# Decode attention reworked: value products with probabilities stationary, a 0/1 selection matmul, and scores and page loads moved one sample ahead

A Trainium2 kernel in raw Bass, reviewed for correctness before it was run.

## The reference

~~~python
import math
import jax, jax.numpy as jnp
from jax import lax
import numpy as np
D_MODEL = 1024
BATCH = 1
SEQ = 512
DEPTH = 2
DEC_BATCH = 8
DEC_SEQ = 8
PAST_LEN = 1024
PAGE_SIZE = 128
N_A = DEPTH // 2
N_B = DEPTH - N_A
A_HEADS = 8
A_DK = 128
A_DV = 128
A_QK = A_HEADS * A_DK
A_VD = A_HEADS * A_DV
QKV_W = 2 * A_QK + A_VD
A_IN = QKV_W + A_VD + 2 * A_HEADS
A_CONV = 4
A_CHUNK = 64
B_HEADS = 8
B_DH = 64
B_VD = 2 * B_DH
B_QD = 2 * B_HEADS * B_DH
B_KVD = B_QD + B_HEADS * B_VD
ROPE_THETA = 10000.0
Q_BLOCK = 128
D_FF = 2816
F_CONV = 3
EPS = 1e-6
kernel_name = 'yoco_gdn_diffattn_convffn_step'
def rmsnorm(x, g):
    xf = x.astype(jnp.float32)
    y = xf * lax.rsqrt(jnp.mean(xf * xf, axis=-1, keepdims=True) + EPS)
    return (y * g.astype(jnp.float32)).astype(x.dtype)
def l2norm(x):
    xf = x.astype(jnp.float32)
    return xf * lax.rsqrt(jnp.sum(xf * xf, axis=-1, keepdims=True) + EPS)
def causal_dwconv(x, state, w):
    K = w.shape[0]
    L = x.shape[1]
    xx = jnp.concatenate([state.astype(x.dtype), x], axis=1)
    y = xx[:, 0:L] * w[0]
    for i in range(1, K):
        y = y + xx[:, i:i + L] * w[i]
    return y, xx[:, -(K - 1):]
def rope(x, pos):
    half = x.shape[-1] // 2
    inv = 1.0 / (ROPE_THETA ** (jnp.arange(half, dtype=jnp.float32) / half))
    ang = pos.astype(jnp.float32)[:, None] * inv[None, :]
    cos = jnp.cos(ang)[None, :, None, :]
    sin = jnp.sin(ang)[None, :, None, :]
    xf = x.astype(jnp.float32)
    x1, x2 = xf[..., :half], xf[..., half:]
    return jnp.concatenate([x1 * cos - x2 * sin, x2 * cos + x1 * sin], axis=-1).astype(x.dtype)
def gated_delta_chunked(q, k, v, g, beta, S0):
    B, L, H, DK = q.shape
    DV = v.shape[-1]
    C = math.gcd(L, A_CHUNK)
    N = L // C
    def to_chunks(t):
        t = t.reshape((B, N, C, H) + t.shape[3:])
        return jnp.moveaxis(t, (1, 3), (0, 2))
    qc, kc, vc, gc, bc = (to_chunks(t) for t in (q, k, v, g, beta))
    gcum = jnp.cumsum(gc, axis=-1)
    tril = jnp.tril(jnp.ones((C, C), dtype=bool))
    strict = jnp.tril(jnp.ones((C, C), dtype=bool), -1)
    eye = jnp.eye(C, dtype=jnp.float32)
    def step(S, inp):
        qi, ki, vi, gi, bi = inp
        diff = gi[..., :, None] - gi[..., None, :]
        decay = jnp.exp(jnp.where(tril, diff, -jnp.inf))
        kb = ki * bi[..., None]
        lmat = jnp.where(strict, jnp.einsum('bhid,bhjd->bhij', kb, ki) * decay, 0.0)
        rhs = jnp.concatenate([vi * bi[..., None], kb * jnp.exp(gi)[..., None]], axis=-1)
        sol = lax.linalg.triangular_solve(lmat + eye, rhs, left_side=True, lower=True,
                                          unit_diagonal=True)
        u, w = sol[..., :DV], sol[..., DV:]
        v_new = u - jnp.einsum('bhck,bhkv->bhcv', w, S)
        attn = jnp.einsum('bhid,bhjd->bhij', qi, ki) * decay
        o = (jnp.einsum('bhck,bhkv->bhcv', qi * jnp.exp(gi)[..., None], S)
             + jnp.einsum('bhij,bhjv->bhiv', attn, v_new))
        g_last = gi[..., -1]
        S = (S * jnp.exp(g_last)[..., None, None]
             + jnp.einsum('bhck,bhcv->bhkv', ki * jnp.exp(g_last[..., None] - gi)[..., None], v_new))
        return S, o
    S, o = lax.scan(step, S0, (qc, kc, vc, gcum, bc))
    o = jnp.moveaxis(o, (0, 2), (1, 3)).reshape(B, L, H, DV)
    return o, S
def gdn_mixer(h, delta0, conv0, w_in, conv_w, A_log, dt_bias, o_gain, w_out):
    B, L, _ = h.shape
    proj = h @ w_in
    qkv = proj[..., :QKV_W]
    z = proj[..., QKV_W:QKV_W + A_VD]
    b_raw = proj[..., QKV_W + A_VD:QKV_W + A_VD + A_HEADS]
    a_raw = proj[..., QKV_W + A_VD + A_HEADS:]
    qkv, conv_new = causal_dwconv(qkv, conv0, conv_w)
    qkv = jax.nn.silu(qkv)
    q = l2norm(qkv[..., :A_QK].reshape(B, L, A_HEADS, A_DK)) * (A_DK ** -0.5)
    k = l2norm(qkv[..., A_QK:2 * A_QK].reshape(B, L, A_HEADS, A_DK))
    v = qkv[..., 2 * A_QK:].reshape(B, L, A_HEADS, A_DV).astype(jnp.float32)
    beta = jax.nn.sigmoid(b_raw.astype(jnp.float32))
    g = -jnp.exp(A_log.astype(jnp.float32)) * jax.nn.softplus(
        a_raw.astype(jnp.float32) + dt_bias.astype(jnp.float32))
    o, S = gated_delta_chunked(q, k, v, g, beta, delta0.astype(jnp.float32))
    o = rmsnorm(o, o_gain) * jax.nn.silu(z.reshape(B, L, A_HEADS, A_DV).astype(jnp.float32))
    y = o.reshape(B, L, A_VD).astype(h.dtype) @ w_out
    return y, S.astype(h.dtype), conv_new
def conv_ffn(h, conv0, w_up, conv_w, w_down):
    up = h @ w_up
    gate, val = up[..., :D_FF], up[..., D_FF:]
    gate, conv_new = causal_dwconv(gate, conv0, conv_w)
    return (jax.nn.silu(gate) * val) @ w_down, conv_new
def shared_kv(h, pos, kv_norm, w_kv):
    B, L, _ = h.shape
    kv = rmsnorm(h, kv_norm) @ w_kv
    k = rope(kv[..., :B_QD].reshape(B, L, 2 * B_HEADS, B_DH), pos)
    v = kv[..., B_QD:].reshape(B, L, B_HEADS, B_VD)
    return k, v
def diff_attention(q, k, v, q_pos, k_pos, lam):
    B, Lq = q.shape[:2]
    QB = math.gcd(Lq, Q_BLOCK)
    nb = Lq // QB
    qb = q.reshape(B, nb, QB, 2 * B_HEADS, B_DH).swapaxes(0, 1)
    pb = q_pos.reshape(nb, QB)
    scale = B_DH ** -0.5
    def block(args):
        qi, pi = args
        s = jnp.einsum('bqhd,bkhd->bhqk', qi, k).astype(jnp.float32) * scale
        s = jnp.where(k_pos[None, None, None, :] <= pi[None, None, :, None], s, -jnp.inf)
        p = jax.nn.softmax(s, axis=-1).reshape(B, B_HEADS, 2, QB, s.shape[-1])
        a = p[:, :, 0] - lam * p[:, :, 1]
        return jnp.einsum('bhqk,bkhe->bqhe', a.astype(v.dtype), v)
    o = lax.map(block, (qb, pb))
    return o.swapaxes(0, 1).reshape(B, Lq, B_HEADS, B_VD)
def diff_layer(h, k_all, v_all, q_pos, k_pos, w_q, lam_vecs, subln, w_out, lam_init):
    B, L, _ = h.shape
    q = rope((h @ w_q).reshape(B, L, 2 * B_HEADS, B_DH), q_pos)
    lv = lam_vecs.astype(jnp.float32)
    lam = jnp.exp(jnp.sum(lv[0] * lv[1])) - jnp.exp(jnp.sum(lv[2] * lv[3])) + lam_init
    o = diff_attention(q, k_all, v_all, q_pos, k_pos, lam)
    o = rmsnorm(o, subln) * (1.0 - lam_init)
    return o.reshape(B, L, B_HEADS * B_VD) @ w_out
def _trunk(x, pos, delta0, dconv0, fconv0, past_k, past_v, p):
    h = x
    deltas, dconvs, fconvs = [], [], []
    k_new = v_new = k_all = v_all = k_pos = None
    for l in range(DEPTH):
        if l < N_A:
            y, S, c = gdn_mixer(rmsnorm(h, p['a_norm'][l]), delta0[l], dconv0[l], p['a_w_in'][l],
                                p['a_conv_w'][l], p['a_A_log'][l], p['a_dt_bias'][l],
                                p['a_o_gain'][l], p['a_w_out'][l])
            h = h + y
            deltas.append(S)
            dconvs.append(c)
        else:
            if l == N_A:
                k_new, v_new = shared_kv(h, pos, p['kv_norm'], p['w_kv'])
                if past_k is None:
                    k_all, v_all, k_pos = k_new, v_new, pos
                else:
                    k_all = jnp.concatenate([past_k, k_new.astype(past_k.dtype)], axis=1)
                    v_all = jnp.concatenate([past_v, v_new.astype(past_v.dtype)], axis=1)
                    k_pos = jnp.concatenate([jnp.arange(past_k.shape[1], dtype=jnp.int32), pos])
            j = l - N_A
            lam_init = 0.8 - 0.6 * math.exp(-0.3 * l)
            h = h + diff_layer(rmsnorm(h, p['b_norm'][j]), k_all, v_all, pos, k_pos, p['b_w_q'][j],
                               p['b_lambda'][j], p['b_subln'][j], p['b_w_out'][j], lam_init)
        y, c = conv_ffn(rmsnorm(h, p['f_norm'][l]), fconv0[l], p['f_w_up'][l], p['f_conv_w'][l],
                        p['f_w_down'][l])
        h = h + y
        fconvs.append(c)
    return (rmsnorm(h, p['final_norm']), jnp.stack(deltas), jnp.stack(dconvs), jnp.stack(fconvs),
            k_new, v_new)
def setup_inputs(seed: int = 0) -> dict:
    key = jax.random.key(seed)
    ks = iter(jax.random.split(key, 40))
    f32 = jnp.float32
    def nrm(shape, scale):
        return jax.random.normal(next(ks), shape, f32) * scale
    def gain(shape):
        return 1.0 + nrm(shape, 0.02)
    n_pages = PAST_LEN // PAGE_SIZE
    n_used = DEC_BATCH * n_pages
    n_pool = n_used + max(n_used // 4, 1)
    page_table = jax.random.permutation(next(ks), n_pool)[:n_used].reshape(
        DEC_BATCH, n_pages).astype(jnp.int32)
    A = jax.random.uniform(next(ks), (N_A, A_HEADS), f32, 1.0, 16.0)
    dt = jnp.exp(jax.random.uniform(next(ks), (N_A, A_HEADS), f32, math.log(1e-3), math.log(1e-1)))
    return {
        'x_prompt': nrm((BATCH, SEQ, D_MODEL), 1.0),
        'x_sample': nrm((DEC_BATCH, DEC_SEQ, D_MODEL), 1.0),
        'state_delta': nrm((N_A, DEC_BATCH, A_HEADS, A_DK, A_DV), 0.1),
        'state_dconv': nrm((N_A, DEC_BATCH, A_CONV - 1, QKV_W), 1.0),
        'state_fconv': nrm((DEPTH, DEC_BATCH, F_CONV - 1, D_FF), 1.0),
        'cache_k': nrm((n_pool, PAGE_SIZE, 2 * B_HEADS, B_DH), 1.0),
        'cache_v': nrm((n_pool, PAGE_SIZE, B_HEADS, B_VD), 1.0),
        'page_table': page_table,
        'a_norm': gain((N_A, D_MODEL)),
        'a_w_in': nrm((N_A, D_MODEL, A_IN), D_MODEL ** -0.5),
        'a_conv_w': nrm((N_A, A_CONV, QKV_W), A_CONV ** -0.5),
        'a_A_log': jnp.log(A),
        'a_dt_bias': dt + jnp.log(-jnp.expm1(-dt)),
        'a_o_gain': gain((N_A, A_DV)),
        'a_w_out': nrm((N_A, A_VD, D_MODEL), A_VD ** -0.5),
        'kv_norm': gain((D_MODEL,)),
        'w_kv': nrm((D_MODEL, B_KVD), D_MODEL ** -0.5),
        'b_norm': gain((N_B, D_MODEL)),
        'b_w_q': nrm((N_B, D_MODEL, B_QD), D_MODEL ** -0.5),
        'b_lambda': nrm((N_B, 4, B_DH), 0.1),
        'b_subln': gain((N_B, B_VD)),
        'b_w_out': nrm((N_B, B_HEADS * B_VD, D_MODEL), (B_HEADS * B_VD) ** -0.5),
        'f_norm': gain((DEPTH, D_MODEL)),
        'f_w_up': nrm((DEPTH, D_MODEL, 2 * D_FF), D_MODEL ** -0.5),
        'f_conv_w': nrm((DEPTH, F_CONV, D_FF), F_CONV ** -0.5),
        'f_w_down': nrm((DEPTH, D_FF, D_MODEL), D_FF ** -0.5),
        'final_norm': gain((D_MODEL,)),
    }
def reference(x_prompt, x_sample, state_delta, state_dconv, state_fconv, cache_k, cache_v, page_table,
              a_norm, a_w_in, a_conv_w, a_A_log, a_dt_bias, a_o_gain, a_w_out,
              kv_norm, w_kv, b_norm, b_w_q, b_lambda, b_subln, b_w_out,
              f_norm, f_w_up, f_conv_w, f_w_down, final_norm):
    params = {'a_norm': a_norm, 'a_w_in': a_w_in, 'a_conv_w': a_conv_w, 'a_A_log': a_A_log,
              'a_dt_bias': a_dt_bias, 'a_o_gain': a_o_gain, 'a_w_out': a_w_out,
              'kv_norm': kv_norm, 'w_kv': w_kv, 'b_norm': b_norm, 'b_w_q': b_w_q,
              'b_lambda': b_lambda, 'b_subln': b_subln, 'b_w_out': b_w_out,
              'f_norm': f_norm, 'f_w_up': f_w_up, 'f_conv_w': f_conv_w, 'f_w_down': f_w_down,
              'final_norm': final_norm}
    bp, lp = x_prompt.shape[:2]
    dt = x_prompt.dtype
    pos_p = jnp.arange(lp, dtype=jnp.int32)
    y_prompt, p_delta, p_dconv, p_fconv, p_k, p_v = _trunk(
        x_prompt, pos_p,
        jnp.zeros((N_A, bp, A_HEADS, A_DK, A_DV), dt),
        jnp.zeros((N_A, bp, A_CONV - 1, QKV_W), dt),
        jnp.zeros((DEPTH, bp, F_CONV - 1, D_FF), dt),
        None, None, params)
    bs, ls = x_sample.shape[:2]
    past_len = page_table.shape[1] * cache_k.shape[1]
    past_k = cache_k[page_table].reshape(bs, past_len, 2 * B_HEADS, B_DH)
    past_v = cache_v[page_table].reshape(bs, past_len, B_HEADS, B_VD)
    pos_s = past_len + jnp.arange(ls, dtype=jnp.int32)
    y_sample, s_delta, s_dconv, s_fconv, s_k, s_v = _trunk(
        x_sample, pos_s, state_delta, state_dconv, state_fconv, past_k, past_v, params)
    return (y_prompt, y_sample, p_delta, p_dconv, p_fconv, p_k, p_v,
            s_delta, s_dconv, s_fconv, s_k, s_v)
_drawn_inputs = setup_inputs
def setup_inputs(seed=0):
    import zlib
    import numpy as np
    out = dict(_drawn_inputs(seed))
    spreads = {}
    factors = {'a_o_gain': 3.75, 'kv_norm': 2.85, 'b_norm': 5.566, 'b_subln': 6.295, 'final_norm': 2.79}
    for name, (base, spread) in spreads.items():
        noise = np.random.default_rng([zlib.crc32(name.encode()), seed]).standard_normal(out[name].shape)
        drawn = base * np.exp(spread * noise) if base else spread * noise
        out[name] = __import__('jax').numpy.asarray(drawn.astype(out[name].dtype))
    for name, factor in factors.items():
        out[name] = (out[name] * factor).astype(out[name].dtype)
    return out
~~~

## The kernel before

This version passed the check below.

Parts that the change does not touch are left out, as marked.

~~~python
from contextlib import ExitStack
import concourse.bass as bass
from concourse import mybir
F32 = mybir.dt.float32
FR = mybir.dt.float32r
I32 = mybir.dt.int32
ALU = mybir.AluOpType
ACT = mybir.ActivationFunctionType
AX = mybir.AxisListType
P = 128
D = 1024
KB = D // P
SEQ = 512
NS = 8
TS = 8
ST = NS * TS
T = SEQ + ST
HALF = T // 2
TD = T + ST
NT = SEQ // P
H = 8
QKV = 3 * H * P
NQ = QKV // P
A_IN = QKV + H * P + 2 * H
CA = 4
CF = 3
FF = 2816
NF = FF // P
PAST = 1024
PAGE = 128
NPG = PAST // PAGE
EPS = 1e-6
LAM_INIT = 0.8 - 0.6 * 0.7408182206817179
SA = CA - 1 + TS
SF = CF - 1 + TS
LA = SEQ + CA - 1 + NS * SA
LF = SEQ + CF - 1 + NS * SF
RA = NS * (CA - 1) + CA
RF = NS * (CF - 1) + CF
TA = (NS + 1) * (CA - 1)
TF = (NS + 1) * (CF - 1)
DELTA_LINKS, DELTA_ACT, DELTA_POOL, PROMPT_LINKS = 30, 10, 10, 20
C_ID, C_ONE, C_PROMPT, C_SAMPLE = 0, 128, 256, 768
C_SAME = 1280
C_SEQ16 = 1408
C_CAUSAL = 1424
C_NEW = 1552
C_COS = 2064
C_SIN = 2384
C_MAP = 2704
C_END = 2706
O_BASE = 16512
O_HT = 0
O_ACC = O_HT + KB * T
O_SQ = O_ACC + T
O_RB = O_SQ + T
O_C = O_RB + T
O_SM = O_C + 2720
O_S = O_SM + 1100
O_NT = O_S + H * P
O_W = O_NT + 2 * KB * TD
O_R = O_W + 12288
END = 53144
def yoco_step(nc, io):
# ... lines 65 to 71 left out
    with ctx:
# ... lines 73 to 82 left out
        PS = ctx.enter_context(nc.psum_tensor("PS", [P, 8, 512], F32))
        def sem(name):
            return ctx.enter_context(nc.semaphore(name))
# ... lines 86 to 110 left out
        C = at(O_C, C_END)
        ident, ones = C[:, C_ID:C_ID + P], C[:, C_ONE:C_ONE + P]
        S = at(O_S, H, P)
# ... lines 114 to 163 left out
        X = at(oq, NT + 1, D)
# ... lines 165 to 174 left out
        rowsA = at(o + 4 * LA + NQ * (RA + TA), QKV)
        gB = at(O_NT, 16, 512)
        gA = at(O_NT + 16 * 512, 16, 512)
        assert O_NT + 32 * 512 == oq
        SS = at(O_NT, 4, 16, P)
        woutA = Slots(o, 2, P)
# ... lines 181 to 194 left out
        KT = at(o, H, PAST); woutB = Slots(o, 2, P); o += 8192
        QT = at(o, H, T); oh, oh_f = at_r(o, H, T), as_f(o, H, T); o += H * T
        OT = at(o, H, T); ol = at_r(o, H, T)
        tok = [at(o, 512), at(o + 512, 512)]
        ra, rbb = at(o + 1024, 512), at(o + 1536, 512)
        cosr, sinr = at(o + 2048, NT + 1, 64), at(o + 2368, NT + 1, 64)
        o += H * T
        KTn = at(o, H, ST); o += H * ST
        Vn = at(o, D); o += D
        Kr = at(O_NT + 4608, NPG, D)
        Vr = at(O_NT + 12800, NPG, D)
        o = O_NT
        QZ = at(o, NT, 2, P); o += 1024
        Pm = [at(o + n * 1024, 2, 512) for n in range(2)]; o += 2048
        Am = [at(o + n * 512, 512) for n in range(2)]; o += 1024
        ATm = [at(O_S + n * 512, 512) for n in range(2)]
        om = [at(o + n * P, P) for n in range(2)]; o += 256
        QD = at(O_NT, 1152)
        Pd = at(O_NT + 1152, PAST + ST)
        PTd = at(O_NT + 2304, NPG + 1, P)
        ob = at(O_NT + 2304 + 1152, P)
        sqo, rbo = sq, rb
        ytok = [at(O_R + n * D, D) for n in range(2)]
        ld_c, ld_x, ld_g, ld_ra, ld_sm, ld_ab, ld_pt = (sem(n) for n in (
            "ld_c", "ld_x", "ld_g", "ld_ra", "ld_sm", "ld_ab", "ld_pt"))
        ld_in = [sem(f"ld_in{n}") for n in range(2)]
        ld_wo = [sem(f"ld_wo{n}") for n in range(2)]
        ld_up = [sem(f"ld_up{n}") for n in range(4)]
        ld_dn = [sem(f"ld_dn{n}") for n in range(2)]
        ld_rf = sem("ld_rf")
        PER_WO, PER_UP, PER_DN = 16 * KB // 2, 16 * NF // 2, 16 * KB // 2
        ld_kv = [sem(f"ld_kv{n}") for n in range(2)]
        ld_ss = sem("ld_ss")
        ld_kp = [sem(f"ld_kp{n}") for n in range(NPG)]
        ld_vp = [sem(f"ld_vp{n}") for n in range(NPG)]
        out_s, out_k = sem("out_s"), [sem("out_k0"), sem("out_k1")]
        out_rows = sem("out_rows")
        out_y = [sem("out_y0"), sem("out_y1")]
        ct_done, ct_evac = sem("ct_done"), sem("ct_evac")
# ... lines 234 to 244 left out
        up_pad, up_conv, up_silu, up_act, up_tail = (sem(n) for n in ("up_pad", "up_conv", "up_silu", "up_act", "up_tail"))
        stgA = [sem("stgA0"), sem("stgA1")]
        stgP = [sem("stgP0"), sem("stgP1")]
        gpe = [sem("gpe0"), sem("gpe1")]
        gdv = [sem("gdv0"), sem("gdv1")]
        gac = [sem("gac0"), sem("gac1")]
        gpl = [sem("gpl0"), sem("gpl1")]
        gfree = [sem("gfree0"), sem("gfree1")]
        stgD, stgE, stgF = ([sem(f"stg{c}{g}") for g in range(2)] for c in "DEF")
        s_zero, s_dec, s_prod, s_prod_out, s_upd_mm, s_upd = (sem(n) for n in (
            "s_zero", "s_dec", "s_prod", "s_prod_out", "s_upd_mm", "s_upd"))
        s_gx, s_vexp, s_decay = sem("s_gx"), sem("s_vexp"), sem("s_decay")
        s_out = sem("s_out")
        kv_mm, rope_read, rope_done, v_done, kt_tr, kt_ev = (sem(n) for n in (
            "kv_mm", "rope_read", "rope_done", "v_done", "kt_tr", "kt_ev"))
        lam_v, lam_e, lam_ok = sem("lam_v"), sem("lam_e"), sem("lam_ok")
        pq, psc, pmx, pex, pam, pat, pae, ppv, pov, pot, poe = (sem(n) for n in (
            "pq", "psc", "pmx", "pex", "pam", "pat", "pae", "ppv", "pov", "pot", "poe"))
        k_tr, k_evD, k_evA, d_q, d_sc, d_mx, d_ex, d_pn, d_pt, d_pe, d_pv, d_o = (sem(n) for n in (
            "k_tr", "k_evD", "k_evA", "d_q", "d_sc", "d_mx", "d_ex", "d_pn", "d_pt", "d_pe", "d_pv", "d_o"))
        sl_sq, sl_mm, sl_rb, sl_done = sem("sl_sq"), sem("sl_mm"), sem("sl_rb"), sem("sl_done")
        yt_done, yt_evac = sem("yt_done"), sem("yt_evac")
        B_IN, B_WO, B_DN = 0, [32, 48], [40, 56]
        W_IN, W_WO, W_UP, W_KV = 0, [32, 96], [40, 104], 84
        X_A, X_Z, X_F, X_KV, X_O = 0, 8, [16, 40], 24, 32
        def halves(bank):
            return PS[:, bank:bank + 2, 0:HALF]
        def two(v):
            return v.rearrange("p (a b) -> p a b", a=2)
        def bc(v, n):
            return v.unsqueeze(2).to_broadcast([v.shape[0], v.shape[1], n])
        def bu(v, n):
            return v.unsqueeze(1).to_broadcast([v.shape[0], n, v.shape[1]])
        def u4(v):
            return v.rearrange("p (u c) -> p u c", u=4)
        class Chain:
            def __init__(self, eng, s):
                self.eng, self.s, self.n, self.off = eng, s, 0, 0
            def link(self, ins):
                self.n += 1
                ins.then_inc(self.s, 1)
                self.eng.wait_ge(self.s, self.off + self.n)
            def enter(self, off):
                self.off, self.at = off, self.n
            def leave(self, per, count):
                assert self.n - self.at == per, (self.n - self.at, per)
                self.n, self.off = self.at + per * count, 0
        R_DVE = [1, 3, 4, 5, 6, 7, 8, 9, 10, 11, 12, 14, 16, 17]
        R_ACT = [1, 2, 4, 5, 6, 7, 9, 10, 11, 13, 15, 16]
        R_POOL = [1, 2, 14, 16]
        ROUNDS = 17
# ... lines 296 to 300 left out
        SQK, SQQ, GX = DD, DA, DE
        block = ctx.enter_context(nc.Block())
        @block.sync
        def _(sp):
            for s, n in ((cm_evac, 2), (siluA, 2), (tailA_done, 2), (up_act, 2), (up_tail, 2), (d_o, 1),
                         (psc, 4), (pex, 4), (pam, 4), (pat, 4), (pae, 4), (ppv, 4), (poe, 4)):
                sp.sem_inc(s, n)
            with nc.allow_non_contiguous_dma(reason="small rows"):
                sp.dma_start(C, consts).then_inc(ld_c, 16)
                sp.dma_start(X[:, 0:NT, :], x_prompt[0].rearrange("(t p) d -> p t d", p=P)).then_inc(ld_x, 16)
# ... lines 311 to 326 left out
            def first_two(w, slots, sems):
                for n in range(2):
                    sp.dma_start(slots[n], w[:, :, n * P:(n + 1) * P]).then_inc(sems[n], 16)
            def stream(w, slots, sems, iters, done, base, started=False):
                if not started:
                    first_two(w, slots, sems)
                with sp.Fori(1, iters) as i:
                    for n in range(2):
                        sp.wait_ge(done, base + 2 * i + (n - 1))
                        sp.dma_start(slots[n], w[:, :, bass.ds(2 * P * i + n * P, P)]).then_inc(sems[n], 16)
            stream(w_in, inW.raw, ld_in, 16, w_lo, W_IN)
            sp.wait_ge(tr_evac, 1)
# ... lines 339 to 386 left out
            def out_kv(n):
                c = n % 2
                for t in range(NT + 1):
                    rows = P if t < NT else ST
                    m = 5 * c + t
                    if n < 2:
                        sp.wait_ge(rope_done, m + 1)
                        src, s = tok[m % 2][0:rows, :], out_k[m % 2]
                        kd, sd = p_k, s_k
                    else:
                        sp.wait_ge(v_done, m + 1)
                        src, s = (Vp[:, t, c * 512:(c + 1) * 512] if t < NT else Vn[0:ST, c * 512:(c + 1) * 512]), out_s
                        kd, sd = p_v, s_v
                    dst = (kd[0].rearrange("t h d -> t (h d)")[t * P:(t + 1) * P, c * 512:(c + 1) * 512] if t < NT
                           else sd.rearrange("s t h d -> (s t) (h d)")[:, c * 512:(c + 1) * 512])
                    sp.dma_start(dst, src).then_inc(s, 16)
            for n in range(12):
                if n >= 2:
                    sp.wait_ge(w_lo, W_KV + n - 1)
                sp.dma_start(kvW.raw[n % 2], kvq[n]).then_inc(ld_kv[n % 2], 16)
                if n % 2 and 3 <= n < 11:
                    out_kv((n - 3) // 2)
            sp.wait_ge(kv_mm, 30)
            sp.wait_ge(kt_tr, 20)
            sp.wait_ge(out_k[0], 16 * 5)
            sp.wait_ge(out_k[1], 16 * 5)
            sp.wait_ge(ld_pt, 16)
            def page(cache, ring, s, j, sems, n, free=None, count=None):
                idx = sp.value_load(pages[0:1, n], min_val=0, max_val=cache_k.shape[0] - 1)
                if free is not None:
                    sp.wait_ge(free, count)
                sp.dma_start(ring[:, j, :], cache[bass.ds(idx, 1)].rearrange("a p h d -> p (a h d)")
                             ).then_inc(sems[j], 16)
            for j in range(NPG):
                page(cache_k, Kr, 0, j, ld_kp, slice(j, j + 1))
            for j in range(NPG):
                page(cache_v, Vr, 0, j, ld_vp, slice(j, j + 1))
            with sp.Fori(1, NS) as s:
                for j in range(NPG):
                    page(cache_k, Kr, s, j, ld_kp, bass.ds(NPG * s + j, 1), k_tr, NPG * s + (j + 1 - NPG))
                for j in range(NPG):
                    page(cache_v, Vr, s, j, ld_vp, bass.ds(NPG * s + j, 1), d_pv, s)
            sp.wait_ge(k_tr, NPG * NS)
            sp.wait_ge(d_sc, NS)
            stream(b_w_out[0].rearrange("(k p) n -> p k n", p=P), woutB.raw, ld_wo, 4, w_lo, W_WO[1])
            ffn(1)
            for t in range(NT + 1):
                sp.wait_ge(yt_evac, t + 1)
                rows = P if t < NT else ST
                dst = y_prompt[0, t * P:(t + 1) * P, :] if t < NT else y_sample.rearrange("s t d -> (s t) d")
                sp.dma_start(dst, ytok[t % 2][0:rows, :]).then_inc(out_y[t % 2], 16)
            sp.wait_ge(out_y[0], 16 * 3)
            sp.wait_ge(out_y[1], 16 * 2)
            sp.wait_ge(out_rows, 16 * 6)
            sp.wait_ge(out_s, 16 * 10)
            sp.wait_ge(out_k[0], 16 * 5)
            sp.wait_ge(out_k[1], 16 * 5)
        @block.tensor
        def _(pe):
            def mm(out, lhsT, rhs, start=True, stop=True):
                return nc.tensor.matmul(out, lhsT, rhs, start=start, stop=stop)
            def tr(out, in_, n=P):
                return nc.tensor.transpose(out, in_, ident[0:n, 0:n])
            pe.wait_ge(ld_c, 16)
            pe.wait_ge(ld_g, 16 * 8)
# ... lines 452 to 466 left out
            def mm3(out, wh, wl, h, l, start, stop):
                mm(out, wh, h, start, False)
                mm(out, wh, l, False, False)
                return mm(out, wl, h, False, stop)
            def norm(n, bank, whole=True, tokens=None):
                pe.wait_ge(acc_ready, n + 1)
                for h in range(2 if whole else 0):
                    last = mm(PS[:, bank + h, 0:HALF], ones, acc[:, h * HALF:(h + 1) * HALF])
                if tokens is not None:
                    for t in range(NT):
                        mm(PS[:, tokens, t:t + 1], acc[:, t * P:(t + 1) * P], ones[:, 0:1])
# ... lines 478 to 518 left out
            def delta(groups, it, sample):
                cp = C_SAMPLE if sample else C_PROMPT
                U = C[:, cp:cp + P]
# ... lines 522 to 526 left out
                for r in range(1, ROUNDS + 1):
                    for g in groups:
                        G = gA if g == 0 else gB
# ... lines 530 to 728 left out
            pe.wait_ge(v_done, 10)
            with pe.Fori(0, H) as p:
                def scores(qt):
                    pe.wait_ge(pex, 4 * p + qt + 3)
                    for m in range(2):
                        last = mm(PS[:, 2 * (qt % 2) + m, 0:(qt + 1) * P], QZ[:, qt, m, :],
                                  KTp[:, bass.ds(p, 1), 0:(qt + 1) * P].rearrange("p a n -> p (a n)"))
                    last.then_inc(psc, 1)
                def values(qt):
# ... lines 738 to 744 left out
                    for kt in range(qt + 1):
                        last = mm(PS[:, 6 + qt % 2, 0:P], ATm[qt % 2][:, kt * P:(kt + 1) * P],
                                  Vp[:, kt, bass.ds(p * P, P)], kt == 0, kt == qt)
                    last.then_inc(ppv, 1)
                def turn(qt):
                    pe.wait_ge(pov, 4 * p + qt + 1)
                    tr(PS[:, 6 + qt % 2, P:2 * P], om[qt % 2]).then_inc(pot, 1)
                pe.wait_ge(pq, 2 * p + 3)
                scores(0)
                scores(1)
                values(0)
                scores(2)
                turn(0)
                values(1)
                scores(3)
                turn(1)
                values(2)
                turn(2)
                values(3)
                turn(3)
            pe.wait_ge(poe, 4 * H + 4)
            def turn_pages(s, first):
                for j in range(NPG):
                    pe.wait_ge(ld_kp[j], 16 * s + 16)
                    if not (first and j < 2):
                        ev = k_evA if j % 2 == 0 else k_evD
                        pe.wait_ge(ev, 4 * s + j // 2)
                    b = 3 + 2 * (j % 2)
                    for q in range(H):
                        last = tr(PS[:, b + q // 4, (q % 4) * P:(q % 4 + 1) * P], Kr[:, j, q * P:(q + 1) * P])
                    last.then_inc(k_tr, 1)
            def decode(s, more):
                pe.wait_ge(d_q, s + 1)
                pe.wait_ge(k_evA, 4 * s + 4)
                pe.wait_ge(k_evD, 4 * s + 4)
                pe.wait_ge(d_o, s + 1)
                for c in range(3):
                    for q in range(H):
                        rhs = KT[:, q, c * 512:(c + 1) * 512] if c < 2 else KTn[:, q, :]
                        last = mm(PS[:, c, 0:512 if c < 2 else ST], QD[:, q * P:(q + 1) * P], rhs,
                                  q == 0, q == H - 1)
                last.then_inc(d_sc, 1)
                if more:
                    turn_pages(s + 1, False)
                pe.wait_ge(d_pn, s + 1)
                for j in range(NPG + 1):
                    b = 7 if j < 4 else 2 if j < 8 else 1
                    if j < NPG:
                        last = tr(PS[:, b, (j % 4) * P:(j % 4 + 1) * P], Pd[:, j * P:(j + 1) * P])
                    else:
                        last = tr(PS[0:ST, b, 0:P], Pd[:, PAST:PAST + ST])
                last.then_inc(d_pt, 1)
                pe.wait_ge(d_pe, 2 * s + 2)
                for j in range(NPG):
                    pe.wait_ge(ld_vp[j], 16 * s + 16)
                for q in range(H):
                    for j in range(NPG + 1):
                        k = P if j < NPG else ST
                        v = Vr[:, j, q * P:(q + 1) * P] if j < NPG else Vn[0:ST, q * P:(q + 1) * P]
                        last = mm(PS[:, 0, 16 * q:16 * q + 16], v, PTd[0:k, j, 16 * q:16 * q + 16],
                                  j == 0, j == NPG)
                last.then_inc(d_pv, 1)
            turn_pages(0, True)
            with pe.Fori(0, NS - 1) as s:
                decode(s, True)
            decode(NS - 1, False)
            with pe.Fori(0, H) as p:
                pe.wait_ge(sl_sq, p + 1)
                for h in range(2):
                    last = mm(PS[:, h, 0:HALF], ones, sqo[:, h * HALF:(h + 1) * HALF])
                last.then_inc(sl_mm, 1)
            pe.wait_ge(xl_ready, X_O + 8)
            channels3(4, woutB, W_WO[1], oh, ol, B_WO[1])
            ffn(1)
            norm(4, 0)
            pe.wait_ge(n_ready, 8)
            pe.wait_ge(tr_evac, 3)
            for t in range(NT + 1):
                rows = P if t < NT else ST
                if t >= 2:
                    pe.wait_ge(yt_evac, t - 1)
                for k in range(KB):
                    last = tr(PS[0:rows, 2 + 2 * (t % 2) + k // 4, (k % 4) * P:(k % 4 + 1) * P],
                              nT[:, k, t * P:t * P + rows])
                last.then_inc(yt_done, 1)
        @block.vector
        def _(dve):
            V = nc.vector
# ... lines 833 to 848 left out
            def low(k, base, n):
                dve.wait_ge(xh_ready, base + k + 1)
                if n is None:
                    tt(xl[:, k, 0:T], hT[:, k, :], xh_f[:, k, 0:T], ALU.subtract).then_inc(xl_ready, 1)
                else:
# ... lines 854 to 868 left out
            tt(wab_l, wab, wab_hf, ALU.subtract).then_inc(ab_x, 1)
            def norm(n, dst, wait_rb):
                dve.wait_ge(rb_ready, wait_rb)
                for k in range(KB):
# ... lines 873 to 898 left out
            link(tt(lamt, lamv[:, 0::2, :], lamv[:, 1::2, :], ALU.mult))
            V.tensor_reduce(lams, lamt, AX.X, ALU.add).then_inc(lam_v, 1)
            dve.wait_ge(lam_e, 1)
            link(V.scalar_tensor_tensor(nlam, lame[:, 1:2], -LAM_INIT, lame[:, 0:1], ALU.add, ALU.subtract))
            V.scalar_tensor_tensor(rowc, C[:, C_MAP + 1:C_MAP + 2], nlam, C[:, C_MAP:C_MAP + 1], ALU.mult,
                                   ALU.add).then_inc(lam_ok, 1)
            def pads(pad, b, taps_):
                r = SEQ - HALF
# ... lines 907 to 944 left out
            def delta(groups, it, sample):
                for r in range(1, ROUNDS + 1):
                    for g in groups:
                        if r not in R_DVE:
                            continue
                        G = gA if g == 0 else gB
# ... lines 951 to 953 left out
                        M = [C[:, cp + P * n:cp + P * (n + 1)] for n in range(4)]
# ... lines 955 to 1010 left out
                        elif r == 16:
                            tt(G[:, OO, :], b[1], G[:, TQ, :], ALU.add).then_inc(stgD[g], 1)
                            if not sample:
                                pool(14)
# ... lines 1015 to 1041 left out
            for u in range(4):
                dve.wait_ge(s_upd_mm, u + 1)
                dve.wait_ge(s_decay, u + 1)
                v = SS[:, u].rearrange("p (c a) n -> p c (a n)", c=4)
                tt(v, v, PS[:, 4:8, :], ALU.add).then_inc(s_upd, 1)
            def residual(base, xbase=None, n=None):
                for m in range(KB):
                    dve.wait_ge(cm_done, base + m + 1)
                    tt(two(hT[:, m, :]), halves(2 * (m % 2)), two(hT[:, m, :]), ALU.add).then_inc(cm_evac, 1)
                    if xbase is not None and m:
                        low(m - 1, xbase, n)
# ... lines 1053 to 1112 left out
            def rope(r, m, t, c):
# ... lines 1114 to 1127 left out
                if r >= 2:
                    dve.wait_ge(kt_tr, r - 1)
                    if r < 12:
                        dve.wait_ge(out_k[r % 2], 16 * (r // 2))
                tt(tok[r % 2][0:rows, :], ra[0:rows, :], rbb[0:rows, :], ALU.add).then_inc(rope_done, 1)
            for n in range(6):
                for q in (2 * n + 2, 2 * n + 3):
# ... lines 1135 to 1140 left out
            with dve.Fori(0, H) as p:
# ... lines 1142 to 1149 left out
                def mix(qt):
# ... lines 1151 to 1156 left out
                    V.scalar_tensor_tensor(Am[qt % 2][:, 0:n], Pm[qt % 2][:, 1, 0:n], rl[:, qt, 1:2],
                                           Am[qt % 2][:, 0:n], ALU.mult, ALU.add).then_inc(pam, 1)
                def head_out(qt):
                    dve.wait_ge(ppv, 4 * p + qt + 5)
                    copy(om[qt % 2], PS[:, 6 + qt % 2, 0:P]).then_inc(pov, 1)
                def head_turned(qt):
                    dve.wait_ge(pot, 4 * p + qt + 1)
                    copy(OT[:, bass.ds(p, 1), qt * P:(qt + 1) * P].rearrange("p a b -> p (a b)"),
                         PS[:, 6 + qt % 2, P:2 * P]).then_inc(poe, 1)
                soft(0)
# ... lines 1167 to 1180 left out
                head_turned(3)
                ch.leave(PROMPT_LINKS, H)
            def turned2(s, j):
                dve.wait_ge(k_tr, NPG * s + j + 1)
                b = 3 + 2 * (j % 2)
                copy(KT[:, 0:4, j * PAGE:(j + 1) * PAGE], PS[:, b, :].rearrange("p (q n) -> p q n", q=4))
                copy(KT[:, 4:8, j * PAGE:(j + 1) * PAGE], PS[:, b + 1, :].rearrange("p (q n) -> p q n", q=4)
                     ).then_inc(k_evD, 1)
            def decode(s, more):
                dve.wait_ge(d_sc, s + 1)
                link(tt(PS[:, 2, 0:ST], PS[:, 2, 0:ST],
                        C[:, bass.ds(C_NEW + ST * s, ST)] if more else C[:, C_NEW + ST * s:C_NEW + ST * (s + 1)],
                        ALU.add))
                link(V.tensor_reduce(dmx[:, 0:1], PS[:, 0:2, :], AX.XY, ALU.max))
                link(V.tensor_reduce(dmx[:, 1:2], PS[:, 2, 0:ST], AX.X, ALU.max))
                link(tt(dmx[:, 0:1], dmx[:, 0:1], dmx[:, 1:2], ALU.max))
                V.tensor_scalar(dnm, dmx[:, 0:1], -0.125, None, ALU.mult).then_inc(d_mx, 1)
                if more:
                    for j in (1, 3):
                        turned2(s + 1, j)
                dve.wait_ge(d_ex, s + 1)
                link(tt(drl[:, 0:1], dl[:, 0:1], dl[:, 1:2], ALU.add))
                link(V.reciprocal(drl[:, 0:1], drl[:, 0:1]))
                link(tt(drl[:, 0:1], drl[:, 0:1], rowc, ALU.mult))
                V.tensor_scalar(Pd, Pd, drl[:, 0:1], None, ALU.mult).then_inc(d_pn, 1)
                if more:
                    for j in (5, 7):
                        turned2(s + 1, j)
                dve.wait_ge(d_pt, s + 1)
                copy(PTd[:, 0:4, :].rearrange("p a b -> p (a b)"), PS[:, 7, :]).then_inc(d_pe, 1)
                dve.wait_ge(d_pv, s + 1)
                link(copy(ob, PS[:, 0, 0:P]))
                o3 = ob.rearrange("p (q m t) -> p q m t", q=H, m=2)
                dst = (OT[:, :, bass.ds(SEQ + TS * s, TS)] if more else OT[:, :, SEQ + TS * s:SEQ + TS * (s + 1)])
                tt(dst, o3[:, :, 0, :], o3[:, :, 1, :], ALU.add).then_inc(d_o, 1)
            dve.wait_ge(lam_ok, 1)
            for j in (1, 3, 5, 7):
                turned2(0, j)
            with dve.Fori(0, NS - 1) as s:
                ch.enter(8 * s)
                decode(s, True)
                ch.leave(8, NS - 1)
            decode(NS - 1, False)
            dve.wait_ge(d_o, NS + 1)
            with dve.Fori(0, H) as p:
                dve.wait_ge(sl_rb, p + 1)
                v = OT[:, bass.ds(p, 1), :].rearrange("p a b -> p (a b)")
                V.scalar_tensor_tensor(v, v, hgT[:, 1:2], rbo, ALU.mult, ALU.mult).then_inc(sl_done, 1)
            for m in range(H):
                dve.wait_ge(xh_ready, X_O + m + 1)
                tt(ol[:, m, :], OT[:, m, :], oh_f[:, m, :], ALU.subtract).then_inc(xl_ready, 1)
            residual(B_WO[1], X_F[1], 4)
            ffn(1)
            norm(5, nT, 5)
            for t in range(NT + 1):
                rows = P if t < NT else ST
                dve.wait_ge(yt_done, t + 1)
                if t >= 2:
                    dve.wait_ge(out_y[t % 2], 16 * (t // 2))
                copy(two(ytok[t % 2][0:rows, :]), PS[0:rows, 2 + 2 * (t % 2):4 + 2 * (t % 2), :]).then_inc(yt_evac, 1)
        @block.scalar
        def _(act):
            A = nc.scalar
# ... lines 1244 to 1247 left out
            def copy(out, in_):
                return A.activation(out, in_, ACT.Copy)
            def norm(n, bank, whole=True, tokens=None):
                act.wait_ge(nrm_mm, n + 1)
                if n == 0:
                    act.wait_ge(eps_set, 2)
                if tokens is not None:
                    link(f(rt, PS[:, tokens, 0:NT + 1], ACT.Ln, bias=eps, scale=1.0 / D))
                if whole:
                    link(f(two(rb), halves(bank), ACT.Ln, bias=eps, scale=1.0 / D))
                if tokens is not None:
                    ins = f(rt, rt, ACT.Exp, scale=-0.5)
                    if whole:
# ... lines 1261 to 1264 left out
            def high(k, n):
                if n is None:
                    copy(xh[:, k, 0:T], hT[:, k, :]).then_inc(xh_ready, 1)
                else:
# ... lines 1269 to 1311 left out
            def delta(groups, it, sample):
                for g in groups:
                    G = gA if g == 0 else gB
                    act.wait_ge(gfree[g], it + 1)
                    for hq, slots in ((0, ((QS, ACT.Copy), (SQQ, ACT.Square))), (H, ((SQK, ACT.Square),))):
                        for s, fn in slots:
# ... lines 1318 to 1320 left out
                            else:
                                src = qkvT[:, hq + 4 * g:hq + 4 * g + 4, bass.ds(it * P, P)]
                                dst = u4(G[:, s, :])
                            f(dst, src, fn).then_inc(stgA[g], 1)
                for r in range(1, ROUNDS + 1):
                    for g in groups:
                        if r not in R_ACT:
                            continue
                        G = gA if g == 0 else gB
# ... lines 1330 to 1393 left out
            def ffn(l):
# ... lines 1395 to 1397 left out
                norm(1 + 2 * l, 4)
                def pair(i, n, more):
                    act.wait_ge(up_done, NF * l + 2 * i + (n + 1))
                    if more:
# ... lines 1402 to 1419 left out
            def turned(r):
# ... lines 1421 to 1424 left out
                if t < NT:
                    copy(dst[:, 4 * c:4 * c + 4, t * P:(t + 1) * P], src).then_inc(kt_ev, 1)
                elif r < 10:
                    copy(KTn[:, 4 * c:4 * c + 4, :], src[:, :, 0:ST]).then_inc(kt_ev, 1)
# ... lines 1429 to 1437 left out
            for n in range(6):
# ... lines 1439 to 1443 left out
                if n in (2, 3):
                    for t in range(NT + 1):
# ... lines 1446 to 1448 left out
                        dst = Vp[:, t, c] if t < NT else Vn[0:ST, c]
                        A.activation(dst, PS[0:rows, t, :], ACT.Copy, scale=rt[0:rows, t:t + 1]).then_inc(v_done, 1)
                else:
                    for t in range(NT):
# ... lines 1453 to 1456 left out
            turned(19)
            with act.Fori(0, H) as p:
                def ex(qt):
                    n = (qt + 1) * P
# ... lines 1461 to 1478 left out
                at_(3)
            def turned2(s, j):
                act.wait_ge(k_tr, NPG * s + j + 1)
                b = 3 + 2 * (j % 2)
                copy(KT[:, 0:4, j * PAGE:(j + 1) * PAGE], PS[:, b, :].rearrange("p (q n) -> p q n", q=4))
                copy(KT[:, 4:8, j * PAGE:(j + 1) * PAGE], PS[:, b + 1, :].rearrange("p (q n) -> p q n", q=4)
                     ).then_inc(k_evA, 1)
            def decode(s, more):
                act.wait_ge(d_mx, s + 1)
                f(two(Pd[:, 0:PAST]), PS[:, 0:2, :], ACT.Exp, bias=dnm, scale=0.125, accum_out=dl[:, 0:1])
                f(Pd[:, PAST:PAST + ST], PS[:, 2, 0:ST], ACT.Exp, bias=dnm, scale=0.125,
                  accum_out=dl[:, 1:2]).then_inc(d_ex, 1)
                if more:
                    for j in (0, 2, 4, 6):
                        turned2(s + 1, j)
                act.wait_ge(d_pt, s + 1)
                copy(PTd[:, 4:8, :].rearrange("p a b -> p (a b)"), PS[:, 2, :])
                copy(PTd[0:ST, 8, :], PS[0:ST, 1, 0:P]).then_inc(d_pe, 1)
            for j in (0, 2, 4, 6):
                turned2(0, j)
            with act.Fori(0, NS - 1) as s:
                decode(s, True)
            decode(NS - 1, False)
            with act.Fori(0, H) as p:
                ch.enter(1 * p)
                act.wait_ge(sl_mm, p + 1)
                link(f(two(rbo), halves(0), ACT.Ln, bias=eps, scale=1.0 / P))
                f(rbo, rbo, ACT.Exp, scale=-0.5).then_inc(sl_rb, 1)
                ch.leave(1, H)
            for m in range(H):
                act.wait_ge(sl_done, H if m == 0 else m + 1)
                copy(oh[:, m, :], OT[:, m, :]).then_inc(xh_ready, 1)
            out_product(1, woutB, None)
            ffn(1)
            norm(4, 0)
        @block.gpsimd
        def _(pool):
            G_ = nc.gpsimd
# ... lines 1517 to 1524 left out
            def squares(n, loop, ready, base):
                pool.wait_ge(ready, base + 1)
                link(G_.memset(acc, 0.0))
                if not loop:
                    for m in range(KB):
                        pool.wait_ge(ready, base + m + 1)
                        link(mul(sq, hT[:, m, :], hT[:, m, :]))
                        link(G_.tensor_tensor(acc, acc, sq, ALU.add))
                else:
                    with pool.Fori(0, KB) as m:
                        ch.enter(3 * m)
                        pool.wait_ge(ready, base + 1 + m)
                        take_wait()
                        v = hT[:, bass.ds(m, 1), :].rearrange("p a b -> p (a b)")
                        link(mul(sq, v, v))
                        link(G_.tensor_tensor(acc, acc, sq, ALU.add))
                        ch.leave(3, KB)
                pool.sem_inc(acc_ready, 1)
            def low(w, n, idx):
# ... lines 1544 to 1576 left out
            def delta(groups, it, sample):
                cp = C_SAMPLE if sample else C_PROMPT
                M = [C[:, cp + P * n:cp + P * (n + 1)] for n in range(4)]
                for g in groups:
                    G = gA if g == 0 else gB
# ... lines 1582 to 1587 left out
                    for s, hq in ((KS, H), (VS, 2 * H)):
# ... lines 1589 to 1591 left out
                        else:
                            src = qkvT[:, hq + 4 * g:hq + 4 * g + 4, bass.ds(it * P, P)]
                            dst = u4(G[:, s, :])
                        copy(dst, src).then_inc(stgP[g], 1)
                    mul(u4(G[:, GX, :]), bu(M[0], 4), bc(gt, P)).then_inc(stgP[g], 1)
                for r in R_POOL:
                    for g in groups:
                        G = gA if g == 0 else gB
# ... lines 1600 to 1652 left out
            def ffn(l):
                for n in range(4):
                    low(upW, n, W_UP[l] + n)
                pool.wait_ge(rb_ready, 2 + 2 * l)
                def pair(i, n, more, idx):
                    if more:
                        for v in range(2):
# ... lines 1660 to 1699 left out
            link(G_.memset(QD, 0.0))
            def place(s, dyn):
                for m in range(2):
                    r = slice(64 * m, 64 * m + 64)
                    src = QT[r, :, bass.ds(SEQ + TS * s, TS)] if dyn else QT[r, :, SEQ + TS * s:SEQ + TS * (s + 1)]
                    ins = copy(QD[r, :].rearrange("p (q x) -> p q x", x=144)[:, :, 8 * m:8 * m + 8], src)
                ins.then_inc(d_q, 1)
            place(0, False)
            with pool.Fori(1, NS) as s:
                ch.enter(s + (-1))
                pool.wait_ge(d_sc, s)
                take_wait()
                place(s, True)
                ch.leave(1, NS - 1)
            pool.wait_ge(d_o, NS + 1)
            mul(sqo, OT[:, 0, :], OT[:, 0, :]).then_inc(sl_sq, 1)
            with pool.Fori(1, H) as p:
# ... lines 1717 to 1756 left out
_INS = ["x_prompt", "x_sample", "state_delta", "state_dconv", "state_fconv", "cache_k", "cache_v", "page_table",
        "a_norm", "a_w_in", "a_conv_w", "a_A_log", "a_dt_bias", "a_o_gain", "a_w_out", "kv_norm", "w_kv", "b_norm",
        "b_w_q", "b_lambda", "b_subln", "b_w_out", "f_norm", "f_w_up", "f_conv_w", "f_w_down", "final_norm"]
_OUTS = [(1, SEQ, D), (NS, TS, D), (1, 1, H, P, P), (1, 1, CA - 1, QKV), (2, 1, CF - 1, FF), (1, SEQ, 2 * H, 64),
         (1, SEQ, H, P), (1, NS, H, P, P), (1, NS, CA - 1, QKV), (2, NS, CF - 1, FF), (NS, TS, 2 * H, 64),
         (NS, TS, H, P)]
def kernel(**inputs):
# ... lines 1764 to 1768 left out
    def give(name, a):
        arrays[name] = a
        args.append(nc.dram_tensor(name, a.shape, mybir.dt.from_np(a.dtype), kind="ExternalInput").ap())
# ... lines 1772 to 1774 left out
    for n, shape in enumerate(_OUTS):
        args.append(nc.dram_tensor(f"out_{n}", shape, F32, kind="ExternalOutput").ap())
# ... lines 1777 to 1780 left out
~~~

## The change

The paged decode attention is restructured so that each cached value page is streamed as the wide moving operand. The transposed probabilities are stationary, giving all 128 (head, map, token) rows against all 1024 value columns in two PSUM banks. A small 0/1 matrix `sel` then picks each head's own rows, adds the two maps and turns the result into the `OT` layout through one short matmul per head. The next sample's scores are issued while the current result is evacuated, key pages are fetched one sample further ahead, and each value page is refilled as soon as its own products are done.

~~~diff
--- before.py
+++ after.py
@@ -211,9 +211,10 @@
         om = [at(o + n * P, P) for n in range(2)]; o += 256
         QD = at(O_NT, 1152)
         Pd = at(O_NT + 1152, PAST + ST)
         PTd = at(O_NT + 2304, NPG + 1, P)
-        ob = at(O_NT + 2304 + 1152, P)
+        sel = at(O_NT + 3456, ST)
+        Od = at(O_NT + 3584, D)
         sqo, rbo = sq, rb
         ytok = [at(O_R + n * D, D) for n in range(2)]
         ld_c, ld_x, ld_g, ld_ra, ld_sm, ld_ab, ld_pt = (sem(n) for n in (
             "ld_c", "ld_x", "ld_g", "ld_ra", "ld_sm", "ld_ab", "ld_pt"))
@@ -259,10 +260,10 @@
             "kv_mm", "rope_read", "rope_done", "v_done", "kt_tr", "kt_ev"))
         lam_v, lam_e, lam_ok = sem("lam_v"), sem("lam_e"), sem("lam_ok")
         pq, psc, pmx, pex, pam, pat, pae, ppv, pov, pot, poe = (sem(n) for n in (
             "pq", "psc", "pmx", "pex", "pam", "pat", "pae", "ppv", "pov", "pot", "poe"))
-        k_tr, k_evD, k_evA, d_q, d_sc, d_mx, d_ex, d_pn, d_pt, d_pe, d_pv, d_o = (sem(n) for n in (
-            "k_tr", "k_evD", "k_evA", "d_q", "d_sc", "d_mx", "d_ex", "d_pn", "d_pt", "d_pe", "d_pv", "d_o"))
+        k_tr, k_evD, k_evA, d_q, d_sc, d_mx, d_ex, d_pn, d_pt, d_pe, d_pv, d_o, d_ov, d_sel = (sem(n) for n in (
+            "k_tr", "k_evD", "k_evA", "d_q", "d_sc", "d_mx", "d_ex", "d_pn", "d_pt", "d_pe", "d_pv", "d_o", "d_ov", "d_sel"))
         sl_sq, sl_mm, sl_rb, sl_done = sem("sl_sq"), sem("sl_mm"), sem("sl_rb"), sem("sl_done")
         yt_done, yt_evac = sem("yt_done"), sem("yt_evac")
         B_IN, B_WO, B_DN = 0, [32, 48], [40, 56]
         W_IN, W_WO, W_UP, W_KV = 0, [32, 96], [40, 104], 84
@@ -420,13 +421,21 @@
             for j in range(NPG):
                 page(cache_k, Kr, 0, j, ld_kp, slice(j, j + 1))
             for j in range(NPG):
                 page(cache_v, Vr, 0, j, ld_vp, slice(j, j + 1))
-            with sp.Fori(1, NS) as s:
+            def next_k(s, dyn):
                 for j in range(NPG):
-                    page(cache_k, Kr, s, j, ld_kp, bass.ds(NPG * s + j, 1), k_tr, NPG * s + (j + 1 - NPG))
+                    page(cache_k, Kr, s, j, ld_kp, bass.ds(NPG * s + j, 1) if dyn else slice(NPG * s + j, NPG * s + j + 1),
+                         k_tr, NPG * s + (j + 1 - NPG))
+            def next_v(s, dyn):
                 for j in range(NPG):
-                    page(cache_v, Vr, s, j, ld_vp, bass.ds(NPG * s + j, 1), d_pv, s)
+                    page(cache_v, Vr, s, j, ld_vp, bass.ds(NPG * s + j, 1) if dyn else slice(NPG * s + j, NPG * s + j + 1),
+                         d_pv, (NPG + 1) * s + (j + 1 - (NPG + 1)))
+            next_k(1, False)
+            with sp.Fori(1, NS - 1) as s:
+                next_k(s + 1, True)
+                next_v(s, True)
+            next_v(NS - 1, False)
             sp.wait_ge(k_tr, NPG * NS)
             sp.wait_ge(d_sc, NS)
             stream(b_w_out[0].rearrange("(k p) n -> p k n", p=P), woutB.raw, ld_wo, 4, w_lo, W_WO[1])
             ffn(1)
@@ -772,40 +781,54 @@
                     b = 3 + 2 * (j % 2)
                     for q in range(H):
                         last = tr(PS[:, b + q // 4, (q % 4) * P:(q % 4 + 1) * P], Kr[:, j, q * P:(q + 1) * P])
                     last.then_inc(k_tr, 1)
-            def decode(s, more):
+            def scores(s, between=None):
                 pe.wait_ge(d_q, s + 1)
                 pe.wait_ge(k_evA, 4 * s + 4)
                 pe.wait_ge(k_evD, 4 * s + 4)
-                pe.wait_ge(d_o, s + 1)
-                for c in range(3):
+                for c in (2, 0, 1):
+                    if c == 1 and between is not None:
+                        between()
                     for q in range(H):
                         rhs = KT[:, q, c * 512:(c + 1) * 512] if c < 2 else KTn[:, q, :]
                         last = mm(PS[:, c, 0:512 if c < 2 else ST], QD[:, q * P:(q + 1) * P], rhs,
                                   q == 0, q == H - 1)
                 last.then_inc(d_sc, 1)
+            def select(s):
+                pe.wait_ge(d_ov, 2 * s + 2)
+                for q in range(H):
+                    last = mm(PS[:, 7, TS * q:TS * (q + 1)], Od[:, q * P:(q + 1) * P], sel[:, TS * q:TS * (q + 1)])
+                last.then_inc(d_sel, 1)
+            def decode(s, more):
                 if more:
                     turn_pages(s + 1, False)
                 pe.wait_ge(d_pn, s + 1)
+                pe.wait_ge(d_o, s + 1)
                 for j in range(NPG + 1):
                     b = 7 if j < 4 else 2 if j < 8 else 1
                     if j < NPG:
                         last = tr(PS[:, b, (j % 4) * P:(j % 4 + 1) * P], Pd[:, j * P:(j + 1) * P])
                     else:
                         last = tr(PS[0:ST, b, 0:P], Pd[:, PAST:PAST + ST])
                 last.then_inc(d_pt, 1)
                 pe.wait_ge(d_pe, 2 * s + 2)
-                for j in range(NPG):
-                    pe.wait_ge(ld_vp[j], 16 * s + 16)
-                for q in range(H):
-                    for j in range(NPG + 1):
-                        k = P if j < NPG else ST
-                        v = Vr[:, j, q * P:(q + 1) * P] if j < NPG else Vn[0:ST, q * P:(q + 1) * P]
-                        last = mm(PS[:, 0, 16 * q:16 * q + 16], v, PTd[0:k, j, 16 * q:16 * q + 16],
-                                  j == 0, j == NPG)
-                last.then_inc(d_pv, 1)
+                if more:
+                    pe.wait_ge(k_evA, 4 * s + 8)
+                for j in range(NPG + 1):
+                    k = P if j < NPG else ST
+                    if j < NPG:
+                        pe.wait_ge(ld_vp[j], 16 * s + 16)
+                    for c in range(2):
+                        v = Vr[:, j, c * 512:(c + 1) * 512] if j < NPG else Vn[0:ST, c * 512:(c + 1) * 512]
+                        last = mm(PS[:, 3 + c, :], PTd[0:k, j, :], v, j == 0, j == NPG)
+                    last.then_inc(d_pv, 1)
+                if more:
+                    scores(s + 1, lambda: select(s))
+                else:
+                    select(s)
             turn_pages(0, True)
+            scores(0)
             with pe.Fori(0, NS - 1) as s:
                 decode(s, True)
             decode(NS - 1, False)
             with pe.Fori(0, H) as p:
@@ -1207,20 +1230,22 @@
                     for j in (5, 7):
                         turned2(s + 1, j)
                 dve.wait_ge(d_pt, s + 1)
                 copy(PTd[:, 0:4, :].rearrange("p a b -> p (a b)"), PS[:, 7, :]).then_inc(d_pe, 1)
-                dve.wait_ge(d_pv, s + 1)
-                link(copy(ob, PS[:, 0, 0:P]))
-                o3 = ob.rearrange("p (q m t) -> p q m t", q=H, m=2)
+                dve.wait_ge(d_pv, (NPG + 1) * s + (NPG + 1))
+                copy(Od[:, 0:512], PS[:, 3, :]).then_inc(d_ov, 1)
+                dve.wait_ge(d_sel, s + 1)
                 dst = (OT[:, :, bass.ds(SEQ + TS * s, TS)] if more else OT[:, :, SEQ + TS * s:SEQ + TS * (s + 1)])
-                tt(dst, o3[:, :, 0, :], o3[:, :, 1, :], ALU.add).then_inc(d_o, 1)
+                copy(dst, PS[:, 7, 0:ST].rearrange("p (q t) -> p q t", q=H)).then_inc(d_o, 1)
             dve.wait_ge(lam_ok, 1)
+            rows = ident.rearrange("p (q m t) -> p q m t", q=H, m=2)
+            link(tt(sel.rearrange("p (q t) -> p q t", q=H), rows[:, :, 0, :], rows[:, :, 1, :], ALU.add))
             for j in (1, 3, 5, 7):
                 turned2(0, j)
             with dve.Fori(0, NS - 1) as s:
-                ch.enter(8 * s)
+                ch.enter(7 * s)
                 decode(s, True)
-                ch.leave(8, NS - 1)
+                ch.leave(7, NS - 1)
             decode(NS - 1, False)
             dve.wait_ge(d_o, NS + 1)
             with dve.Fori(0, H) as p:
                 dve.wait_ge(sl_rb, p + 1)
@@ -1493,8 +1518,10 @@
                         turned2(s + 1, j)
                 act.wait_ge(d_pt, s + 1)
                 copy(PTd[:, 4:8, :].rearrange("p a b -> p (a b)"), PS[:, 2, :])
                 copy(PTd[0:ST, 8, :], PS[0:ST, 1, 0:P]).then_inc(d_pe, 1)
+                act.wait_ge(d_pv, (NPG + 1) * s + (NPG + 1))
+                copy(Od[:, 512:D], PS[:, 4, :]).then_inc(d_ov, 1)
             for j in (0, 2, 4, 6):
                 turned2(0, j)
             with act.Fori(0, NS - 1) as s:
                 decode(s, True)
~~~

## The check

The check is the build for the chip, then a run in the instruction-level simulator with its race detector on. The run must end, and the outputs must be finite and agree with the reference within bounds. The ways it can end:

A. it passes
B. a data race: two accesses to the same memory (SBUF, PSUM or DRAM) that nothing orders, a PSUM bank conflict among them
C. a semaphore race: a wait that different increments can meet, or an increment or clear that is not ordered with a wait and can change what the wait sees
D. deadlock or hang: instructions wait on each other for ever, whether the build finds the cycle, the simulator stops, or the run times out
E. NaN or inf turns up in an output or on the way
F. wrong values: finite, but they differ from the reference by more than the check allows
G. a read of memory that was never written or still holds another tile's data, or an access out of bounds
H. the build refuses the kernel: no space, an operand or instruction that the hardware rules do not allow, or a check of the builder such as low-precision accumulation
I. the chip stops the program with an error

## The review, before the run

**PSUM banks (highest risk).**
- Values now accumulate in banks 3 and 4, which `turn_pages` also uses for even pages. With `more`, the guard is `pe.wait_ge(k_evA, 4 * s + 8)`. ACT makes four `k_evA` increments per sample, so this means all even pages of sample s+1 have been read out. In the last decode, banks 3/4 last held values(6), released by `d_ov >= 14` in `select(6)`.
- `turn_pages(s + 1)` page 0 rewrites banks 3/4 after values(s-1). `select(s-1)` waited for `d_ov >= 2s` earlier in PE order, so DVE's bank 3 read and ACT's bank 4 read are finished.
- Bank 7: `select(s)` follows `d_pe >= 2s+2`, so DVE has read the transposes. The next transposes follow `pe.wait_ge(d_o, s + 1)`, so DVE has read the selection; `d_o` starts at 1.
- Banks 2, 0, 1: early `scores(s+1)` overwrites the old scores and transposes. DVE's reductions and ACT's exponentials precede `d_pn`; ACT's reads of banks 2 and 1 precede `d_pe`. The dropped `d_o` wait guarded bank 0 as the value output, a use that is gone.
- Accumulation: the two value groups sit in different banks. Each `select` matmul starts and stops in its own 8 columns of bank 7; the Trainium skill (PSUM page) says a starting matmul clears written bits, not data, so earlier columns survive.

**Semaphore counts.**
- `d_pv` rises 9 per sample. DVE and ACT wait for 9s+9. SP waits for 9s+j-8 = 9(s-1)+j+1, exactly page j of the previous sample.
- `d_ov` and `d_pe` each take one increment from DVE and one from ACT. Neither engine can run a sample ahead, because its next increment needs PE work that follows the wait.
- `d_sel` reaches s+1 per sample; `d_o` ends at 9 = NS+1, as the later waits expect.
- DVE links per decode are now 7 (four before `d_mx`, three before `d_pn`), matching `ch.enter(7 * s)` and `ch.leave(7, NS - 1)`. The extra `sel` link lies outside the loop.

**Deadlock.** SP issues K(1), then for s=1..6 K(s+1) and V(s), then V(7). K(s+1) waits for `turn_pages(s)`, which runs inside decode(s-1) before values(s-1). V(s) waits for values(s-1), whose pages were issued a trip earlier. `select(s)` sits inside `scores(s+1)`, whose `k_evA`, `k_evD` and `d_q` needs are met without `d_sel` or `d_o`. No cycle.

**SBUF.**
- `sel` occupies offsets 3456–3520 and `Od` 3584–4608 from `O_NT`. `PTd` ends at 3456 and `Kr` starts at 4608. Prompt `Am` overlaps both and `om` overlaps `Od`, but their readers finish before the final `poe`.
- `Od` is rewritten only after `d_pv` of the next sample, later in PE order than the previous `select`. The skill's TensorE page says matmuls complete in program order.
- `PTd`, `Pd` and `QD` rewrites follow `d_pt`, `d_mx` and `d_sc`, each behind its PE reader.
- `KT` for s+1 is written only after `d_sc >= s+1`. `woutB` reuses it after `d_sc >= 8`, and scores(7) is the last reader.
- `sel` is ready before PE reads it, since DVE's first `d_ov` comes later.

**Indices and numerics.** Rows are 16q+8m+t, from the stride of 144 in `QD`. `sel` column 8q+t has ones at 16q+t and 16q+8+t, so the output is [d, 8q+t], matching `OT`. The lambda weight is already in `rowc`. Off-head blocks of `Od` are finite and meet zeros. A 512-column fp32 output fills one bank. Page 8 uses K=64 on `PTd[0:64]` and `Vn[0:ST]`, as before. `Od` is fully written before its read.

**Least trusted place.** The reuse of banks 3/4 by both page transposes and values; the waits above close it. A lesser doubt is SP register pressure from 16 more `value_load` calls and new wait expressions, which this code cannot settle.

A 0.88, B 0.04, C 0.01, D 0.01, E 0.005, F 0.02, G 0.01, H 0.02, I 0.005.

Forecast: A

## The result

The version passed the check.

## Why

The passing run decides it: the build succeeded, the race detector raised nothing, and the outputs were finite and agreed with the reference. The reasons below come from the code. No version with a part left out was run.

**Banks 3 and 4, now shared by page transposes and value products.** Two orders are needed.
- Transposes, then values. Inside `decode(s)`, `turn_pages(s + 1)` puts even pages in banks 3/4, and ACT reads them out. The wait for page 6 in `turn_pages` reaches only `k_evA` 4(s+1)+3, so that wait alone leaves page 6 open. The new `pe.wait_ge(k_evA, 4 * s + 8)` covers page 6 directly. ACT's `d_pe` increment for sample s also stands after its page 6 copies in ACT's order, and the PE waits for `d_pe` first, so the code does not show that the value matmuls would race without the new wait.
- Values, then transposes. `select(s)` begins with `pe.wait_ge(d_ov, 2 * s + 2)`, which needs one increment from DVE (bank 3) and one from ACT (bank 4). It stands in PE order before the next sample's `turn_pages`. A wait for `2 * s + 1` would let one bank be overwritten before it was read.

**Bank 7.** The transposes of pages 0–3 are read before `d_pe` reaches 2s+2, and `select(s)` comes later. The selection is read by DVE before the `d_o` increment. `pe.wait_ge(d_o, s + 1)`, moved ahead of the transposes, holds the next sample's transposes back. The PE's wait for `d_pn` gives the same order less directly, because DVE raises the next sample's `d_pn` after its copy into `OT` in its own order; the code does not show that dropping the `d_o` wait would race.

**Scores one sample ahead.** `scores(s + 1)` rewrites banks 0, 1 and 2 after `d_pn`, which follows the exponentials through `d_ex`, and after `d_pe`, which covers ACT's reads of banks 2 and 1. The old values in bank 0 are gone, so the `d_o` guard is not needed there. `d_sc` is still raised once per sample, after bank 1.

**Counts.** The PE raises `d_pv` nine times per sample. DVE and ACT wait for 9s+9. SP waits for 9s+j−8, the count just after page j of sample s−1. The ninth increment belongs to the new tokens and has no page to refill. Had SP kept `d_pv >= s`, it could have overwritten pages not yet read. DVE has four links before `d_mx` and three before `d_pn`, so `ch.leave(7, NS - 1)` is right; a left-over 8 would have failed the assert in `Chain.leave`.

**Load order.** SP issues K(1), then K(s+1) and V(s) for s = 1 to 6, then V(7). K(s+1) waits for transposes in `decode(s-1)`, and these stand before the value products that V(s) waits for. The value pages those products read, V(s−1), were issued earlier. There is no cycle.

**SBUF.** `sel` takes 3456–3520 and `Od` takes 3584–4608 from `O_NT`, between the end of `PTd` and the start of `Kr`, with nothing to spare at 4608. `Od` of the next sample is written after a later `d_pv`, which follows the previous `select` in PE order.

**Values.** `QD`'s stride of 144 puts head q, map m, token t in row 16q+8m+t. Adding the two m slices of `ident` gives column 8q+t ones at 16q+t and 16q+8+t. The product lands as [d, 8q+t], the layout that the copy to `OT` expects.

The evidence does not settle how close the outputs came to the bounds, or whether the new order is faster.

## On a chip

The waits that keep PE, ACT and DVE apart in banks 3, 4 and 7 are explicit semaphores, so the code gives no reason to expect a collision on a chip. The Trainium skill's PSUM page says that such a collision raises an error and can corrupt data rather than stall. A chip run and its speed are not run.

## The review in hindsight

The review was right. The deciding step was to treat banks 3/4 as two separate hazards and find a line for each: `k_evA` at 4s+8 before the values, and `d_ov` at 2s+2 before the next page transposes. It also worked the SP wait out as 9(s−1)+j+1 instead of accepting the shape of the expression, and walked the K/V issue order through the PE's program order.

The doubt it kept open, SP register pressure from 16 more `value_load` calls, was answered only by the build. The lines shown do not give a register count. The review did not note that ACT's order before `d_pe` and DVE's order before `d_pn` also give two of the orders it credited to `k_evA` and `d_o`; this does not change its verdict.

## What to carry to other kernels

When a PSUM bank gets a second use, look for a wait in each direction: the old reader before the new writer, and the new reader before the old writer comes round again. When a semaphore changes from one increment per trip to several, recompute every wait on it, including those on the loading engine. When work moves a trip ahead, list what the dropped wait used to guard and find where each of those uses is guarded now.
